# A change to a kernel

A Trainium2 kernel in raw Bass. Each change is traced through the code before it is run; then its result is given, and at the end why.

## The inputs

From the reference program:

~~~python
D_MODEL = 1024
BATCH = 1
SEQ = 256
DEPTH = 2
N_MIXERS = 4
NORM_EPS = 1e-6
Q_BLOCK = 128
ROPE_THETA = 10000.0
FFN_HIDDEN = -(-(8 * D_MODEL // 3) // 256) * 256
HEAD_DIM = 64
NSA_HEADS = D_MODEL // HEAD_DIM
NSA_GROUPS = 4
NSA_CMP_STRIDE = 16
NSA_CMP_LEN = 2 * NSA_CMP_STRIDE
NSA_CMP_HIDDEN = 4 * HEAD_DIM
NSA_SEL_LEN = 64
NSA_N_SEL = 16
NSA_N_LOCAL = 2
NSA_WINDOW = 512
NSA_IN = NSA_HEADS * HEAD_DIM + 6 * NSA_GROUPS * HEAD_DIM + 3 * NSA_HEADS
MLA_HEADS = D_MODEL // 64
MLA_Q_LORA = 3 * D_MODEL // 8
MLA_KV_LORA = D_MODEL // 4
MLA_NOPE = 64
MLA_ROPE = 32
MLA_V = 64
MLA_IN = MLA_Q_LORA + MLA_KV_LORA + MLA_ROPE
RET_HEADS = D_MODEL // 256
RET_QK = 256
RET_V = 2 * RET_QK
RET_CHUNK = 128
RET_IN = 2 * RET_HEADS * RET_QK + 2 * RET_HEADS * RET_V
SSD_INNER = 2 * D_MODEL
SSD_HEADDIM = 64
SSD_HEADS = SSD_INNER // SSD_HEADDIM
SSD_GROUPS = 4
SSD_STATE = 128
SSD_CONV = 4
SSD_CHUNK = 128
SSD_CONV_CH = SSD_INNER + 2 * SSD_GROUPS * SSD_STATE
~~~

The reference program's inputs, by name, type and shape:

~~~text
x: float32 [1, 256, 1024]
c: float32 [1, 1024]
positions: int32 [1, 256]
ada_w: float32 [2, 1024, 6144]
ada_b: float32 [2, 6144]
norm_mix: float32 [2, 1024]
norm_ffn: float32 [2, 1024]
ffn_w_in: float32 [2, 1024, 5632]
ffn_w_out: float32 [2, 2816, 1024]
nsa_w_in: float32 [1, 1024, 2608]
nsa_q_norm: float32 [1, 64]
nsa_k_norm: float32 [1, 3, 64]
nsa_cmp_pe: float32 [1, 2, 32, 64]
nsa_cmp_w1: float32 [1, 2, 2048, 256]
nsa_cmp_w2: float32 [1, 2, 256, 64]
nsa_w_out: float32 [1, 1024, 1024]
mla_w_in: float32 [1, 1024, 672]
mla_q_a_norm: float32 [1, 384]
mla_kv_a_norm: float32 [1, 256]
mla_w_q_b: float32 [1, 384, 1536]
mla_w_kv_b: float32 [1, 256, 2048]
mla_q_norm: float32 [1, 96]
mla_k_norm: float32 [1, 96]
mla_w_out: float32 [1, 1024, 1024]
ret_w_in: float32 [0, 1024, 6144]
ret_gn_w: float32 [0, 2048]
ret_w_out: float32 [0, 2048, 1024]
ssd_w_in: float32 [0, 1024, 5152]
ssd_conv_w: float32 [0, 4, 3072]
ssd_conv_b: float32 [0, 3072]
ssd_dt_bias: float32 [0, 32]
ssd_a_log: float32 [0, 32]
ssd_d: float32 [0, 32]
ssd_norm: float32 [0, 2048]
ssd_w_out: float32 [0, 2048, 1024]
~~~

## The kernel

This version passes the check below. Parts that the changes do not touch are left out, as marked.

~~~python
from contextlib import ExitStack
import numpy as np
import concourse.bass as bass
from concourse import mybir
F32 = mybir.dt.float32
F32R = mybir.dt.float32r
BF16 = mybir.dt.bfloat16
I32 = mybir.dt.int32
ACT = mybir.ActivationFunctionType
ALU = mybir.AluOpType
X = mybir.AxisListType.X
P = 128
S = 256
T = S // P
D = 1024
KD = D // P
EPS = 1e-6
MASKED = -1e30
FLOOR = -1e29
TINY = 1e-30
H = 16
DH = 64
G = 4
R = H // G
STRIDE = 16
CLEN = 32
NCMP = S // STRIDE - 1
CP = 32
# ... lines 29 to 31 left out
NG = 3 * H
QL, KVL, ROT, NOPE = 384, 256, 32, 64
DQ = NOPE + ROT
QU = R * DQ
MLA_IN = QL + KVL + ROT
FH = 2816
HU = 256
# ... lines 39 to 45 left out
AQ = D // 4
EARLY = 2
POOL_SEGS = (5, 6, 7, 8, 11)
ADA_ORDER = (3, 4, 2, 5, 6, 7, 8, 9, 10, 11)
BLOCKS = D // AQ
# ... lines 51 to 71 left out
U_KVC, U_KVS, U_KVW, U_QA, U_GATE, U_CMPK, U_QB, U_CMPV = range(8)
# ... lines 73 to 81 left out
PIECES = ((0, 1), (1, 1), (2, 2), (4, 2), (6, 2))
FIRST_PIECES = ((0, 2), (2, 2), (4, 2), (6, 2))
# ... lines 84 to 86 left out
T_H0 = _batches(len(FIRST_PIECES), "st")
# ... lines 88 to 98 left out
T_P0 = _batches(2 * H, "act", "dve")
# ... lines 100 to 103 left out
LATENTS = ((3, 2), (0, 2), (2, 1))
# ... lines 105 to 108 left out
T_P1 = _batches(H, "act", "dve")
# ... lines 110 to 116 left out
def rows_by_pe(seg):
    return sum(s not in POOL_SEGS for s in range(EARLY, seg))
def chunks_by_pe(a):
    return sum(n // KD not in POOL_SEGS for n in range(EARLY * KD, a))
def stationary_number(batch):
    return count_before(TP_EMPTIED, batch, "st")
VEC_GAIN, VEC_LAT, VEC_PE, VEC_NSA, VEC_QK = 0, 32, 37, 69, 73
N_VECS = 75
def trunk(nc, x_in, c_in, positions, ada_w, ada_b, norm_mix, norm_ffn, ffn_w_in, ffn_w_out,
# ... lines 126 to 129 left out
    with ctx:
        def sb(name, shape, dt, stack=ctx):
            return stack.enter_context(nc.sbuf_tensor(name, shape, dt))
        def sem(name):
            return ctx.enter_context(nc.semaphore(name))
# ... lines 135 to 147 left out
        scratch = sb("scratch", [P, 2 * D], F32)
        tfull = sb("tfull", [P, 2, 512], F32)
# ... lines 150 to 156 stand in the diff
        group_heads = sb("group_heads", [P, 1], F32)
        cond_b = sb("cond_b", [P, KD, 32], F32)
        vec_rows = sb("vec_rows", [P, P], F32)
# ... lines 160 to 171 left out
        nmax = sb("nmax", [P, 4, 2], F32)
# ... lines 173 to 177 left out
        nsa_gains = vec_cols[:, VEC_NSA:VEC_QK]
        qk_gain_cols = vec_cols[:, VEC_QK:N_VECS]
        lin = [ctx.enter_context(nc.psum_tensor(f"lin{n}", [P, 512], F32)) for n in range(4)]
        tp = [ctx.enter_context(nc.psum_tensor(f"tp{n}", [P, 512], F32)) for n in range(2)]
        sc = [ctx.enter_context(nc.psum_tensor(f"sc{n}", [P, 512], F32)) for n in range(2)]
        score = [sc[0], sc[1], lin[2], lin[3]]
        CMP_BANKS = [lin[2], lin[3], lin[0], lin[1]]
        first_mods = ExitStack()
        with first_mods:
            ada_first = sb("ada_first", [P, BLOCKS, 2, KD, AQ], F32, first_mods)
        nsa = ExitStack()
        with nsa:
# ... lines 190 to 208 stand in the diff
        with ffn:
            hid_hi = sb("hid_hi", [P, FK * S], F32R, ffn)
            hid_lo = sb("hid_lo", [P, FK * S], F32R, ffn)
# ... lines 212 to 230 left out
        o0 = kdup_o[:, :, :].rearrange("p t n -> p (t n)").rearrange("p (t n) -> p t n", t=T)
        q_tok_flat = q_tok[:, :, :].rearrange("p t n -> p (t n)")
# ... lines 233 to 239 stand in the diff
        hi_ready = sem("hi_ready")
        lo_ready = sem("lo_ready")
        slot_used = sem("slot_used")
# ... lines 243 to 245 left out
        tp_filled = sem("tp_filled")
        tp_empty_act = sem("tp_empty_act")
# ... lines 248 to 250 left out
        st_ready = sem("st_ready")
        ada_landed = [sem(f"ada_landed{n}") for n in range(ARING)]
        first_landed = [sem(f"first_landed{n}") for n in range(2 * BLOCKS)]
# ... lines 254 to 256 left out
        first_scaled = sem("first_scaled")
# ... lines 258 to 262 left out
        ada_biased = sem("ada_biased")
# ... lines 264 to 275 left out
        vec_landed = sem("vec_landed")
        vec_turned = sem("vec_turned")
        vec_ready = sem("vec_ready")
# ... lines 279 to 292 left out
        scored = sem("scored")
        maxed = sem("maxed")
# ... lines 295 to 298 left out
        cmp_added = sem("cmp_added")
        exped = sem("exped")
# ... lines 301 to 349 left out
        def weight_slot(b):
            s = 2 * b
            slot = raw[:, b % RING, :]
            def cut(k, c):
                return slot[:, 0:k * c].rearrange("p (k c) -> p k c", k=k)
            def columns(w, k0, k, c0, c):
                return w.rearrange("(k p) n -> p k n", p=P)[:, k0:k0 + k, c0:c0 + c]
            if s < KVW0:
                return columns(nsa_w_in[0], s, 2, 1024, D), cut(2, D)
            for which, first in ((0, CMPK0), (1, CMPV0)):
                if first <= s < first + 4:
                    return columns(nsa_cmp_w1[0, which], 4 * (s - first), 8, 0, CH), cut(8, CH)
            for first, c0 in NSA_UNITS.items():
                if first <= s < first + 4:
                    return columns(nsa_w_in[0], 2 * (s - first), 4, c0, 512), cut(4, 512)
            if s < OUT0:
                return columns(nsa_w_in[0], 0, KD, QKV, NG), cut(KD, NG)
            for first, w in ((OUT0, nsa_w_out), (OUT1, mla_w_out)):
                if first <= s < first + 8:
                    u, h = divmod(s - first, 4)
                    return columns(w[0], 2 * h, 4, 512 * u, 512), cut(4, 512)
            for layer, first in ((0, DOWN0), (1, DOWN1)):
                if first <= s < first + FK:
                    return columns(ffn_w_out[layer], s - first, 2, 0, D), cut(2, D)
            if s < INB1:
                return columns(mla_w_in[0], 2 * (s - IN1), 4, QL, KVL + ROT), cut(4, KVL + ROT)
            if s < KVB1:
                return columns(mla_w_in[0], 2 * (s - INB1), 4, 0, QL), cut(4, QL)
            if s < QB1:
                return columns(mla_w_kv_b[0], 0, 2, 512 * (s - KVB1), D), cut(2, D)
            return columns(mla_w_q_b[0], 0, 3, QU * ((s - QB1) // 2), QU), cut(3, QU)
# ... lines 381 to 386 left out
        vectors = [(VEC_GAIN + (2 * layer + j) * KD, KD, 0, P, g[layer].rearrange("(k p) -> k p", p=P))
# ... lines 388 to 403 left out
        def _(sp):
            firsts = (c_in[0], norm_mix[0], ada_b[0, 0:D], ada_b[0, D:2 * D])
            for n, src in enumerate(firsts):
# ... lines 407 to 419 stand in the diff
            def load_up(layer, first, b, i):
                load(b, i)
                j = b - first
                k0 = 4 * (j % 2)
                slot = raw[:, b % RING, :].rearrange("p (k two c) -> p k two c", k=4, two=2)
                for side in range(2):
                    c0 = at(i, HU * (j // 2), 2 * HU)
                    src = up_view[layer][:, k0:k0 + 4, side, bass.ds(c0, HU)]
                    sp.dma_start(slot[:, :, side, :], src).then_inc(landed[b % RING], 16)
# ... lines 429 to 456 left out
        def _(pool):
            steps = [0]
            def link(ins):
                steps[0] += 1
                ins.then_inc(pool_step, 1)
                pool.wait_ge(pool_step, steps[0])
# ... lines 463 to 467 left out
            def issue_bias(seg):
# ... lines 469 to 476 left out
                for j in range(4):
                    c0 = s6 * D + AQ * j
                    pool.dma_start(ada_bias[32 * j:32 * j + 1, n % 2, :],
                                   ada_b[layer:layer + 1, c0:c0 + AQ]).then_inc(bias_landed[n % 2], 16)
            link(nc.gpsimd.memset(ident[:], 0.0))
            nc.gpsimd.affine_select(out=ident[:], in_=ident[:], compare_op=ALU.not_equal, fill=1.0, base=0,
                                    pattern=[[-1, P]], channel_multiplier=1).then_inc(ident_ready, 1)
            nc.gpsimd.memset(ada_bias[:], 0.0).then_inc(bias_zero, 1)
            for n in range(ROT // 2):
                f = float(np.float32(np.float64(10000.0) ** (-2.0 * n / ROT)))
                ins = nc.gpsimd.memset(inv[:, n:n + 1], f)
            ins.then_inc(inv_ready, 1)
# ... lines 489 to 500 stand in the diff
                    base=t * P - CLEN + 1, pattern=[[0, H // 2], [-STRIDE, CP]], channel_multiplier=1)
            last.then_inc(consts, 1)
            pool.wait_ge(vec_ones, 1)
            for r0, nr, c0, nc_, src in vectors:
                pool.dma_start(vec_rows[r0:r0 + nr, c0:c0 + nc_], src).then_inc(vec_landed, 16)
            with nc.allow_non_contiguous_dma(reason="vectors laid out over partitions"):
# ... lines 507 to 513 stand in the diff
                if a + ARING < NSEG * KD:
                    if a // KD not in POOL_SEGS:
# ... lines 516 to 556 left out
        def _(act):
# ... lines 558 to 560 left out
            def link(ins):
                steps[0] += 1
                ins.then_inc(act_step, 1)
                act.wait_ge(act_step, steps[0])
# ... lines 565 to 571 left out
            def high_to(n):
                while made[0] < n:
                    high(made[0])
                    made[0] += 1
# ... lines 576 to 586 left out
            def scaled_high(batch, k0, nk, scale, shift=None):
# ... lines 588 to 593 left out
                for k in range(nk):
# ... lines 595 to 598 left out
                    else:
                        ins = nc.scalar.activation(dst, src, ACT.Identity, scale=scale[:, k:k + 1],
                                                   bias=shift[:, k:k + 1])
# ... lines 602 to 609 left out
            def high_from_tp(batch, dst):
                act.wait_ge(tp_filled, batch + 1)
                nc.scalar.activation(dst, tp[batch % 2][:], ACT.Copy).then_inc(st_high, 1)
            def output_high(batch0):
                for m, (k0, nk) in enumerate(PIECES):
                    act.wait_ge(tp_filled, batch0 + m + 1)
                    nc.scalar.activation(st_hi[:, k0:k0 + nk, :].rearrange("p k s -> p (k s)"),
                                         tp[(batch0 + m) % 2][:, 0:nk * S], ACT.Copy).then_inc(st_high, 1)
            def attention(n_items, item0, tp0, prob_b, prob_tb):
                for n in range(n_items + 2):
                    if n < n_items:
# ... lines 621 to 640 stand in the diff
                    for q in range(4):
                        s = up + 4 * u + 4 + q
                        b = s // 2
                        if q == 2 and (u > 0 or i is not None):
                            batch = tp0 + u - 1
                            act.wait_ge(tp_filled, at(i, batch + 1, 2))
                            nc.scalar.activation(hid_hi[:, bass.ds(at(i, (u - 1) * 512, 1024), 512)],
                                                 tp[batch % 2][:], ACT.Copy).then_inc(st_high, 1)
# ... lines 649 to 670 left out
                                 ACT.Silu).then_inc(cond_ready, 1)
# ... lines 672 to 680 stand in the diff
                for t in range(T):
                    bank = lin[2 * (unit % 2) + t]
# ... lines 683 to 685 left out
                    ev = nc.scalar.activation(dst[:, t, c0:c0 + n], bank[:, 0:n], ACT.Copy)
                ev.then_inc(unit_empty_act, 1)
            def blocks_high(b):
                act.wait_ge(a_full, b + 1)
                nc.scalar.activation(a_hi[:].rearrange("p m c -> p (m c)"), scratch[:],
                                     ACT.Copy).then_inc(a_high, 1)
# ... lines 692 to 706 left out
            for b in range(2):
                act.wait_ge(tp_filled, T_KVC + b + 1)
                nc.scalar.activation(kv_t[:, b, :], tp[(T_KVC + b) % 2][:], ACT.Copy).then_inc(tp_empty_act, 1)
                act.wait_ge(tp_empty_act, b + 1)
                for odd in range(2):
                    src = kv_t[64 * odd:64 * odd + 64, b, :].rearrange("p (j s) -> p j s", j=2)
                    act.dma_start(z[0:64, b, odd::2, :], src).then_inc(z_done, 16)
                    act.dma_start(z[64:128, b, odd::2, 0:S - 1], src[:, :, 1:S]).then_inc(z_done, 16)
            def keys_copied(b):
# ... lines 716 to 727 stand in the diff
                nc.scalar.activation(sc_t[:, b * 256:(b + 1) * 256], tp[batch % 2][:, 0:256],
                                     ACT.Copy).then_inc(tp_empty_act, 1)
# ... lines 730 to 736 left out
            nc.scalar.activation(gates_t[:], lin[2 * (U_GATE % 2)][0:NG, 0:S], ACT.Copy).then_inc(
# ... lines 738 to 841 left out
        def _(dve):
# ... lines 843 to 845 left out
            def link(ins):
                steps[0] += 1
                ins.then_inc(dve_step, 1)
                dve.wait_ge(dve_step, steps[0])
# ... lines 850 to 853 left out
            def low_to(n):
                while made[0] < n:
                    low(made[0])
                    made[0] += 1
# ... lines 858 to 888 left out
            def scaled_low(k0, nk):
                m = counts["scaled"]
                counts["scaled"] += 1
                counts["st"] += 1
                dve.wait_ge(st_high, counts["st"])
                nc.vector.tensor_tensor(
                    st_lo[:, k0:k0 + nk, :], tfull[:, m % 2, 0:nk * S].rearrange("p (k s) -> p k s", k=nk),
                    st_hi[:, k0:k0 + nk, :].bitcast(F32), ALU.subtract).then_inc(st_ready, 1)
# ... lines 897 to 906 left out
            def ada_biases(seg):
                n = rows_by_pe(seg)
                dve.wait_ge(ada_used, chunks_by_pe((seg + 1) * KD))
                dve.wait_ge(bias_landed[n % 2], 64 * (n // 2 + 1))
                nc.vector.tensor_tensor(ada_rows[:, seg % 3, :], sc[seg % 2][:, 0:AQ], ada_bias[:, n % 2, :],
                                        ALU.add).then_inc(ada_biased, 1)
# ... lines 913 to 930 left out
            def update_x(unit, row, n, done, first_tile=None):
                for t in range(T):
# ... lines 933 to 945 left out
                    nc.vector.tensor_tensor(xs, xs, tmp, ALU.add).then_inc(resid, 1)
# ... lines 947 to 953 stand in the diff
                    if n < n_items:
                        m = counts["item"]
# ... lines 956 to 968 stand in the diff
                    if n >= 2 * R + 2 and n % R == 2:
                        finish_step(n // R - 2)
            def feed_forward(up, down, unit0, tp0, at_start=lambda: None, at_end=lambda: None):
# ... lines 972 to 1000 left out
                low_to(down + 5)
# ... lines 1002 to 1009 stand in the diff
            nc.vector.tensor_scalar(scale_bias, scale_bias, 1.0, None, ALU.add)
            dve.wait_ge(ident_ready, 1)
            link(nc.vector.tensor_reduce(group_heads[:], ident[:].rearrange("p (g r) -> p g r", r=32)[:, :, 0],
                                         X, ALU.add))
            def block_rows(j):
                dve.wait_ge(first_summed, j + 1)
                if j > 0:
                    dve.wait_ge(first_turned, j)
                nc.vector.tensor_copy(ada_rows[:, 0, :], sc[0][:, 0:AQ])
                nc.vector.tensor_copy(ada_rows[:, 1, :], sc[1][:, 0:AQ]).then_inc(first_rowed, 1)
            def block_columns(j):
                dve.wait_ge(first_turned, j + 1)
                k = slice(2 * j, 2 * j + 2)
                nc.vector.tensor_tensor(ada_cols[:, 0, k], sc[0][:, AQ:AQ + 2], shift_bias[:, k], ALU.add)
                link(nc.vector.tensor_tensor(scale_cols[:, 0, k], sc[1][:, AQ:AQ + 2], scale_bias[:, k], ALU.add))
                nc.vector.tensor_tensor(scale_cols[:, 0, k], scale_cols[:, 0, k], first_cols[:, k],
                                        ALU.mult).then_inc(first_scaled, 1)
# ... lines 1027 to 1039 stand in the diff
            nc.vector.tensor_scalar(nsa_gains[:, 0:1], nsa_gains[:, 0:1], float(DH ** -0.5), None,
                                    ALU.mult).then_inc(scale_in_gain, 1)
            dve.wait_ge(scale_in_gain, 1)
            def normed_keys(b, c0):
                link(nc.vector.tensor_reduce(stat[:, 0, 0:T * G], sq_keys[b].rearrange(
                    "p (n d) -> p n d", d=DH), X, ALU.add))
                reciprocal_roots(T * G, [(T * G, DH)])
                src = proj[:, :, c0:c0 + G * DH].rearrange("p t (g d) -> p t g d", g=G)
                dst = kdup_o[:, b, :].rearrange("p (t g u d) -> p t g u d", t=T, g=G, u=2)
# ... lines 1049 to 1053 left out
            def blocks(b):
# ... lines 1055 to 1058 left out
                for g in range(G):
                    zg = z[:, b, g, :].rearrange("p (c m u) -> p u m c", u=2, m=CM // 2)
                    for hm in range(2):
                        src = zg[:, 0, :, hm:hm + NCMP]
# ... lines 1063 to 1071 left out
            def scaled_copy(batch, dst, gain):
                dve.wait_ge(tp_filled, batch + 1)
                nc.vector.tensor_scalar(dst, tp[batch % 2][:], gain, None, ALU.mult).then_inc(tp_empty_dve, 1)
            def normed_queries(half_of):
                c0 = half_of * D // 2
# ... lines 1077 to 1079 left out
                src = proj[:, :, c0:c0 + D // 2].rearrange("p t (h d) -> p t h d", d=DH)
                nc.vector.tensor_tensor(src, src, stat[:, 3, 0:T * 8].rearrange(
# ... lines 1082 to 1089 stand in the diff
            normed_keys(0, 1536)
            low_to(16)
# ... lines 1092 to 1101 stand in the diff
            dve.wait_ge(unit_empty_act, U_QA + 1)
            normed_queries(0)
# ... lines 1104 to 1179 left out
            def nsa_step(k):
# ... lines 1181 to 1189 left out
                nc.vector.tensor_tensor(tmp.rearrange("p (h d) -> p h d", d=DH),
                                        lin[k % 2][:].rearrange("p (h d) -> p h d", d=DH),
                                        cf.unsqueeze(2).broadcast_to([P, T * R, DH]),
                                        ALU.mult).then_inc(pv_empty, 1)
            def nsa_add(k):
# ... lines 1195 to 1198 left out
                nc.vector.tensor_tensor(og, og, tmp.rearrange("p (t n) -> p t n", t=T),
                                        ALU.add).then_inc(o_steps, 1)
                dve.wait_ge(o_steps, k + 1)
            def between_items(n):
# ... lines 1203 to 1209 stand in the diff
                nc.vector.tensor_scalar(q1_t[0:DQ, R * u + 2:R * u + 4, :].rearrange("p h s -> p (h s)"),
                                        tp[batch % 2][0:DQ, :], qk_gain_cols[0:DQ, 0:1], None,
                                        ALU.mult).then_inc(tp_empty_dve, 1)
# ... lines 1213 to 1271 left out
            def scaled_latent(c0, w, col):
                for t in range(T):
                    src = proj1[:, t, c0:c0 + w]
# ... lines 1275 to 1291 left out
            scaled_low(*LATENTS[2])
            low_to(QB1 + 1)
# ... lines 1294 to 1300 stand in the diff
                    cs_q[:, n], factor, q_gain_row[:, first:first + hw].unsqueeze(1).broadcast_to([P, T, hw]),
                    ALU.mult)
# ... lines 1303 to 1349 left out
            def mla_step(k):
# ... lines 1351 to 1356 left out
                for t in range(T):
                    ins = nc.vector.tensor_tensor(og[:, t], ps[:, t], cf[:, t * R:(t + 1) * R].unsqueeze(
                        2).broadcast_to([P, R, DH]), ALU.mult)
                ins.then_inc(pv_empty, 1)
# ... lines 1361 to 1367 stand in the diff
            update_x(U_OUT1, 0, 0, (slot_used, OUT1 + 4))
            low_to(OUT1 + 10)
# ... lines 1370 to 1377 left out
        def _(pe):
# ... lines 1379 to 1441 left out
            def x_batch(batch0, m):
                k0, nk = (FIRST_PIECES if batch0 == T_H0 else PIECES)[m]
                if k0 in (0, KD // 2):
                    next_tokens()
                transposes(batch0 + m, [scratch[:, t * D + k * P:t * D + (k + 1) * P]
                                        for k in range(k0, k0 + nk) for t in range(T)])
            def o_batch(o):
                def batch(batch0, m):
                    k0, nk = PIECES[m]
# ... lines 1451 to 1467 left out
            def ada_chunk():
                a = next_chunk[0]
                seg, kt = divmod(a, KD)
                n = a - EARLY * KD
                if kt == 0:
                    pe.wait_ge(ada_biased, rows_by_pe(seg - 1))
                    if seg == 9:
                        pe.wait_ge(ada_out, ada_at(8))
                pe.wait_ge(ada_landed[n % ARING], 16 * (n // ARING + 1))
                rows_product(seg, kt, ada_ring[:, n % ARING, :]).then_inc(ada_used, 1)
                next_chunk[0] += 1
                while next_chunk[0] // KD in POOL_SEGS:
                    next_chunk[0] += KD
            def ada_turned(seg):
                pe.wait_ge(ada_biased, rows_by_pe(seg + 1))
# ... lines 1483 to 1504 left out
            def reduce_row(seg):
                wait_acc(seg)
                acc = pool_acc[:, POOL_SEGS.index(seg) % 4, :]
                for n in range(2):
                    ins = nc.tensor.matmul(sc[n][:], ones[:], acc[:, 512 * n:512 * n + 512],
# ... lines 1510 to 1541 stand in the diff
                        nc.tensor.matmul(bank[:, lo:lo + DH], pt[:, P:2 * P], v_of(i, 0), start=True, stop=False)
                        ins = nc.tensor.matmul(bank[:, lo:lo + DH], pt[:, 2 * P:3 * P], v_of(i, 1),
                                               start=False, stop=True)
                        if r == R - 1:
                            ins.then_inc(pv_done, 1)
            def feed_forward(up, down, unit0, tp0, tp_h, at_start=lambda: None, at_end=lambda: None,
                             in_down=lambda: None):
                hid0 = stationary_number(tp0)
                wait_st = st_wait(tp_h, x_batch)
# ... lines 1551 to 1625 left out
            def block_product(j):
                if j > 0:
                    pe.wait_ge(first_scaled, j)
                for seg in (1, 0):
                    pe.wait_ge(first_landed[2 * j + seg], 16)
                    for kt in range(KD):
                        g = 32 * (kt % 4)
                        ins = nc.tensor.matmul(sc[seg][g:g + 32, 0:AQ], cond_b[:, kt, :],
                                               ada_first[:, j, seg, kt, :], start=(kt < 4), stop=(kt >= 4))
                ins.then_inc(first_summed, 1)
            def block_turned(j):
                pe.wait_ge(first_rowed, j + 1)
                for seg in (1, 0):
                    for h in range(2):
                        ins = nc.tensor.matmul(sc[seg][:, AQ + h:AQ + h + 1], ada_rows[:, seg, h * P:(h + 1) * P],
                                               group_heads[:], start=True, stop=True)
                ins.then_inc(first_turned, 1)
            def first_slot(q, unit, kts):
                s = 2 * q + unit
                pe.wait_ge(lo_ready, s + 1)
                for j in kts:
                    k = 2 * q + j
                    for t, (ah, al) in enumerate(stationary(k)):
# ... lines 1649 to 1673 stand in the diff
                unit(u, s0, KT16, CH, lambda k: [(a_hi[:, k, :], a_lo[:, k, :])], among, chunk_after)
            EACH = range(4)
            pe.wait_ge(consts, 1)
            def latent_keys(k):
                if k == 2:
                    for b in range(2):
                        c0 = 1024 + 256 * b
# ... lines 1681 to 1687 stand in the diff
                for m in range(2):
# ... lines 1689 to 1698 left out
            def compressed(b, batch, hidden_batch):
# ... lines 1700 to 1704 left out
                ins.then_inc(tp_filled, 1)
# ... lines 1706 to 1712 stand in the diff
                q, j = divmod(k, 4)
# ... lines 1714 to 1717 left out
                bank = lin[2 * (U_GATE % 2)][0:NG, 0:S]
                nc.tensor.matmul(bank, wh, st_hi[:, k, :], start=(k == 0), stop=False)
                nc.tensor.matmul(bank, wl, st_hi[:, k, :], start=False, stop=False)
# ... lines 1721 to 1727 stand in the diff
                ins = nc.tensor.transpose(tp[T_G % 2][:, t * NG:(t + 1) * NG], gates_t[:, t * P:(t + 1) * P],
                                          ident[0:NG, 0:NG])
            ins.then_inc(tp_filled, 1)
# ... lines 1731 to 1760 left out
            def compressed_values(n):
                if n == 2:
# ... lines 1763 to 1765 left out
                    for j in range(8):
# ... lines 1767 to 1769 left out
                        ins = nc.tensor.matmul(CMP_BANKS[j // 2][:, u * 256:(u + 1) * 256],
                                               probc_t[:, t, (j % 4) * P:(j % 4 + 1) * P],
                                               v_cmp[:].rearrange("p g d -> p (g d)"), start=True, stop=True)
# ... lines 1773 to 1794 stand in the diff
            unit(U_OUT0, OUT0, FOUR, 512, stationary, st_wait(T_O0, o_batch(o0)))
# ... lines 1796 to 1808 left out
            def latent_transposes(m):
                k0, nk = LATENTS[m]
# ... lines 1811 to 1881 left out
~~~

## The check

Each version is built for the chip and then run in the instruction-level simulator with its race detector on. The run must end, and the outputs must be finite and agree with the reference within bounds. A version can fail by a data race, a semaphore race, a deadlock, NaN or inf, wrong values, a read of memory that it has not written, or a refusal by the build. The simulator fills memory that was never written with NaN and refuses most reads of bytes that still belong to an earlier tile.

## Change 1, to the kernel above

~~~diff
--- before.py
+++ after.py
@@ -150,7 +150,7 @@
         ident = sb("ident", [P, P], F32)
         ident_b = sb("ident_b", [P, P], BF16)
         ones = sb("ones", [P, P], F32)
-        tri = sb("tri", [P, P], BF16)
+        tri = sb("tri", [P, 2 * P], BF16)
         cmp_mask = sb("cmp_mask", [P, T, H // 2 * CP], BF16)
         first_rows = sb("first_rows", [4 * KD, P], F32)
         first_cols = sb("first_cols", [P, 3 * KD], F32)
@@ -190,19 +190,17 @@
             proj = sb("proj", [P, T, QKV], F32, nsa)
             kdup_o = sb("kdup_o", [P, 2, T * G * 2 * DH], F32, nsa)
             q_t = sb("q_t", [P, H // 2, S], F32, nsa)
-            k_even = sb("k_even", [P, 2, G, S], F32, nsa)
+            k_pair = sb("k_pair", [P, 2, G, S], F32, nsa)
             z = sb("z", [P, 2, G, S], F32, nsa)
             a_lo = sb("a_lo", [P, CM, G * CP], F32R, nsa)
-            k_odd = sb("k_odd", [P, 2, G, S], F32, nsa)
+            prob_t = sb("prob_t", [P, 3, 3 * P], F32, nsa)
             kc_t = sb("kc_t", [P, 2, G, CP], F32, nsa)
             gates = sb("gates", [P, T, NG], F32, nsa)
             gates_t = sb("gates_t", [NG, S], F32, nsa)
             v_cmp = sb("v_cmp", [P, G, DH], F32, nsa)
             cstat = sb("cstat", [P, 3, H], F32, nsa)
-            k_t = [k_even, k_odd]
         z_flat = z[:].rearrange("p b g s -> p (b g s)")
         prob = z_flat[:, 0:9 * P].rearrange("p (b n) -> p b n", b=3)
-        prob_t = z_flat[:, 9 * P:15 * P].rearrange("p (b n) -> p b n", b=2)
         probc_t = scratch[:, 0:2 * 512].rearrange("p (b n) -> p b n", b=2)
         sc_t = z_flat[:, 3 * 512:4 * 512]
         ffn = ExitStack()
@@ -233,7 +231,7 @@
         k_tok_flat = k_tok[:, :, :, :].rearrange("p t h d -> p (t h d)")
         o1 = q_tok_flat[:, 0:T * D].rearrange("p (t n) -> p t n", t=T)
         prob1 = k_tok_flat[:, 0:9 * P].rearrange("p (b n) -> p b n", b=3)
-        prob1_t = k_tok_flat[:, 9 * P:15 * P].rearrange("p (b n) -> p b n", b=2)
+        prob1_t = k_tok_flat[:, 9 * P:18 * P].rearrange("p (b n) -> p b n", b=3)
         small_in = sem("small_in")
         x_in_done = sem("x_in_done")
         landed = [sem(f"landed{n}") for n in range(RING)]
@@ -407,13 +405,22 @@
                 sp.dma_start(first_rows[n * KD:(n + 1) * KD, :],
                              src.rearrange("(k p) -> k p", p=P)).then_inc(cond_landed, 16)
             sp.dma_start(x[:], x_in[0].rearrange("(t p) n -> p t n", p=P)).then_inc(x_in_done, 16)
-            for j in range(BLOCKS):
+            def first_block(j):
                 for seg in (1, 0):
                     c0 = seg * D + AQ * j
                     sp.dma_start(ada_first[:, j, seg], ada_w[0].rearrange("(k p) n -> p k n", p=P)[
                         :, :, c0:c0 + AQ]).then_inc(first_landed[2 * j + seg], 16)
-                src, dst = weight_slot(j)
-                sp.dma_start(dst, src).then_inc(landed[j], 16)
+            def first_weights(b):
+                src, dst = weight_slot(b)
+                sp.dma_start(dst, src).then_inc(landed[b], 16)
+            first_block(0)
+            first_block(1)
+            first_weights(0)
+            first_block(2)
+            first_weights(1)
+            first_block(3)
+            first_weights(2)
+            first_weights(3)
             def load(b, i=None):
                 if b >= RING or i is not None:
                     sp.wait_ge(lo_ready, at(i, 2 * (b - RING) + 2, 8))
@@ -489,12 +496,11 @@
             nc.gpsimd.memset(ones[:], 1.0)
             nc.gpsimd.memset(ident_b[:], 0.0)
             nc.gpsimd.memset(tri[:], 0.0)
-            nc.gpsimd.memset(v_cmp[:], 0.0)
             link(nc.gpsimd.memset(cmp_mask[:], 0.0))
             nc.gpsimd.affine_select(out=ident_b[:], in_=ident_b[:], compare_op=ALU.not_equal, fill=1.0, base=0,
                                     pattern=[[-1, P]], channel_multiplier=1)
-            nc.gpsimd.affine_select(out=tri[:], in_=tri[:], compare_op=ALU.is_ge, fill=MASKED,
-                                    base=0, pattern=[[-1, P]], channel_multiplier=1)
+            nc.gpsimd.affine_select(out=tri[:, P:2 * P], in_=tri[:, P:2 * P], compare_op=ALU.is_ge,
+                                    fill=-MASKED, base=0, pattern=[[-1, P]], channel_multiplier=1)
             for t in range(T):
                 last = nc.gpsimd.affine_select(
                     out=cmp_mask[:, t, :], in_=cmp_mask[:, t, :], compare_op=ALU.is_ge, fill=MASKED,
@@ -507,7 +513,7 @@
                 for dst, src in smalls:
                     pool.dma_start(dst, src).then_inc(small_in, 16)
             pool.wait_ge(bias_zero, 1)
-            pool.wait_ge(first_landed[2 * BLOCKS - 4], 16)
+            pool.wait_ge(landed[2], 16)
             for a in range(EARLY * KD, EARLY * KD + ARING):
                 issue(a)
             def issue_next(a):
@@ -621,20 +627,18 @@
                         m = item0 + n
                         step, r = divmod(n, R)
                         act.wait_ge(maxed, m + 1)
-                        if n >= 3:
-                            act.wait_ge(tp_filled, tp0 + n - 2)
                         for t in range(T):
                             w = (t + 1) * P
                             c0 = t * P
                             e = nc.scalar.activation(
-                                prob_b[:, n % 3, c0:c0 + w], score[n % 4][:, c0:c0 + w], ACT.Exp,
-                                bias=nmax[:, n % 4, t:t + 1],
+                                prob_b[:, n % 3, c0:c0 + w], prob_b[:, n % 3, c0:c0 + w], ACT.Exp,
+                                bias=nmax[:, n % 4, t:t + 1], scale=-1.0,
                                 accum_out=sums[:, step % 4, t * R + r:t * R + r + 1])
                         e.then_inc(exped, 1)
                     if n >= 2 and TP_EMPTIED[tp0 + n - 2] == "act":
                         b = tp0 + n - 2
                         act.wait_ge(tp_filled, b + 1)
-                        nc.scalar.activation(prob_tb[:, (n - 2) % 2, 0:3 * P], tp[b % 2][:, 0:3 * P],
+                        nc.scalar.activation(prob_tb[:, (n - 2) % 3, 0:3 * P], tp[b % 2][:, 0:3 * P],
                                              ACT.Copy).then_inc(tp_empty_act, 1)
             def feed_forward(up, down, unit0, tp0):
                 def unit(u, i=None):
@@ -672,9 +676,9 @@
             squares_of_x(0, 0)
             squares_of_x(0, 1)
             for m, (k0, nk) in enumerate(FIRST_PIECES):
-                high_to(2 * m + 2)
                 act.wait_ge(first_scaled, m + 1)
                 scaled_high(T_H0 + m, k0, nk, scale_cols[:, 0, k0:k0 + nk], ada_cols[:, 0, k0:k0 + nk])
+                high_to(2 * m + 2)
             def empty_unit(unit, s_end, dst, c0, n, sq=None, ahead=4):
                 high_to(s_end + ahead)
                 unit_done(s_end)
@@ -716,12 +720,9 @@
                 for m in range(2):
                     batch = T_K + 2 * b + m
                     act.wait_ge(tp_filled, batch + 1)
-                    for u in range(2):
-                        half_p = slice(64 * u, 64 * u + 64)
-                        ev = nc.scalar.activation(
-                            k_t[u][half_p, b, 2 * m:2 * m + 2, :].rearrange("p g s -> p (g s)"),
-                            tp[batch % 2][half_p, :], ACT.Copy, scale=nsa_gains[half_p, 2 + b:3 + b])
-                    ev.then_inc(tp_empty_act, 1)
+                    nc.scalar.activation(
+                        k_pair[:, b, 2 * m:2 * m + 2, :].rearrange("p g s -> p (g s)"),
+                        tp[batch % 2][:], ACT.Copy, scale=nsa_gains[:, 2 + b:3 + b]).then_inc(tp_empty_act, 1)
             def hidden_copied(b):
                 batch = (T_SCK, T_SCV)[b]
                 act.wait_ge(tp_filled, batch + 1)
@@ -947,7 +948,7 @@
             def group_norm(src, n_cols, groups, width, squares_buf):
                 link(nc.vector.tensor_tensor(squares_buf, src, src, ALU.mult))
                 return nc.vector.tensor_reduce(stat[:, 0, n_cols:n_cols + groups], squares_buf, X, ALU.add)
-            def attention(n_items, tp0, prob_tb, emit_step, finish_step=lambda k: None,
+            def attention(n_items, item0, tp0, prob_b, prob_tb, emit_step, finish_step=lambda k: None,
                           before=lambda n: None):
                 for n in range(n_items + R + 3):
                     before(n)
@@ -956,13 +957,19 @@
                         counts["item"] += 1
                         dve.wait_ge(scored, m + 1)
                         bank = score[n % 4]
-                        nc.vector.tensor_reduce(nmax[:, n % 4, 0:1], bank[:, 0:P], X, ALU.max, negate=True)
-                        nc.vector.tensor_reduce(nmax[:, n % 4, 1:2], bank[:, P:3 * P], X, ALU.max,
-                                                negate=True).then_inc(maxed, 1)
+                        if n >= 3:
+                            dve.wait_ge(tp_filled, tp0 + n - 2)
+                        for t in range(T):
+                            w = (t + 1) * P
+                            ins = nc.vector.tensor_tensor_reduce(
+                                prob_b[:, n % 3, t * P:t * P + w], bank[:, t * P:t * P + w],
+                                tri[:, 2 * P - w:2 * P], 1.0, -MASKED, ALU.add, ALU.min,
+                                nmax[:, n % 4, t:t + 1])
+                        ins.then_inc(maxed, 1)
                     if 2 <= n < n_items + 2 and TP_EMPTIED[tp0 + n - 2] == "dve":
                         b = tp0 + n - 2
                         dve.wait_ge(tp_filled, b + 1)
-                        nc.vector.tensor_copy(prob_tb[:, (n - 2) % 2, 0:3 * P],
+                        nc.vector.tensor_copy(prob_tb[:, (n - 2) % 3, 0:3 * P],
                                               tp[b % 2][:, 0:3 * P]).then_inc(tp_empty_dve, 1)
                     if n >= 2 * R and n % R == 0:
                         emit_step(n // R - 2)
@@ -1002,8 +1009,6 @@
                 counts["st"] = st0 + FU - 1
                 low_from_tp(tp0 + FU - 1, hid_hi[:, (FU - 1) * 512:FU * 512], hid_lo[:, (FU - 1) * 512:FU * 512])
             nc.vector.memset(vec_rows[:], 1.0).then_inc(vec_ones, 1)
-            nc.vector.memset(kc_t[64:128, 0], 0.0)
-            nc.vector.memset(kc_t[0:64, 1], 0.0)
             dve.wait_ge(cond_ready, 1)
             link(nc.vector.tensor_copy(first_cols[:], lin[2][:, KD:4 * KD]))
             shift_bias, scale_bias = first_cols[:, KD:2 * KD], first_cols[:, 2 * KD:3 * KD]
@@ -1027,13 +1032,17 @@
             normalise_x()
             block_rows(0)
             block_columns(0)
-            for m, (k0, nk) in enumerate(FIRST_PIECES):
-                low_to(2 * m + 1)
-                scaled_low(k0, nk)
-                low_to(2 * m + 2)
-                if m + 1 < BLOCKS:
-                    block_rows(m + 1)
-                    block_columns(m + 1)
+            block_rows(1)
+            scaled_low(*FIRST_PIECES[0])
+            block_columns(1)
+            low_to(2)
+            scaled_low(*FIRST_PIECES[1])
+            for j in (2, 3):
+                block_rows(j)
+                low_to(2 * j)
+                block_columns(j)
+                scaled_low(*FIRST_PIECES[j])
+            low_to(10)
             dve.wait_ge(vec_turned, 1)
             nc.vector.tensor_copy(vec_cols[:], sc[0][:, AQ + 2:AQ + 2 + N_VECS]).then_inc(vec_ready, 1)
             dve.wait_ge(vec_ready, 1)
@@ -1082,8 +1091,9 @@
                     "p (t h) -> p t h", t=T).unsqueeze(3).broadcast_to([P, T, 8, DH]),
                     ALU.mult).then_inc(xn_ready, 1)
             dve.wait_ge(first_summed, BLOCKS)
-            nc.vector.memset(k_even[64:128], 0.0)
-            nc.vector.memset(k_odd[0:64], 0.0)
+            nc.vector.memset(kc_t[64:128, 0], 0.0)
+            nc.vector.memset(kc_t[0:64, 1], 0.0)
+            nc.vector.memset(v_cmp[:], 0.0)
             link(nc.vector.memset(scratch[:], 0.0))
             low_to(12)
             dve.wait_ge(unit_empty_act, 2)
@@ -1092,10 +1102,10 @@
             blocks(0)
             dve.wait_ge(unit_empty_act, 3)
             normed_keys(1, 2048)
-            ada_biases(2)
             low_to(CMPK0)
             blocks_low()
             low_to(QB0)
+            ada_biases(2)
             low_to(QB0 + 2)
             blocks(1)
             low_to(QB0 + 4)
@@ -1203,7 +1213,7 @@
                 compressed_output(n)
                 if n % R == 1 and R <= n < 5 * R:
                     low_to(OUT0 + n // R)
-            attention(2 * H, T_P0, prob_t, nsa_step, nsa_add, between_items)
+            attention(2 * H, 0, T_P0, prob, prob_t, nsa_step, nsa_add, between_items)
             def odd_heads(u):
                 batch = T_Q1 + 2 * u + 1
                 dve.wait_ge(tp_filled, batch + 1)
@@ -1294,7 +1304,7 @@
             sin, cos = cs[:, 0], cs[:, 1]
             hw = ROT // 2
             dve.wait_ge(trig_done, 1)
-            link(nc.vector.tensor_scalar(qk_gain_cols[:, 0:1], qk_gain_cols[:, 0:1], float(DQ ** -0.5), None,
+            link(nc.vector.tensor_scalar(qk_gain_cols[:, 0:1], qk_gain_cols[:, 0:1], -float(DQ ** -0.5), None,
                                          ALU.mult))
             for n, (factor, first) in enumerate(((cos, 0), (sin, hw), (sin, 0), (cos, hw))):
                 ins = nc.vector.tensor_tensor(
@@ -1361,7 +1371,7 @@
             def output_weights(n):
                 if n % R == 1 and n < H:
                     low_to(OUT1 + n // R + 1)
-            attention(H, T_P1, prob1_t, mla_step, before=output_weights)
+            attention(H, 2 * H, T_P1, prob1, prob1_t, mla_step, before=output_weights)
             output_low(T_O1)
             low_to(OUT1 + 8)
             modulation(3, 10)
@@ -1510,32 +1520,34 @@
                                            start=True, stop=True)
                 ins.then_inc(ada_red, 1)
             def attention(n_items, item0, tp0, step0, q_of, k_of, v_of, prob_b, prob_tb,
-                          before=lambda n: None):
-                for n in range(n_items + 3):
+                          before=lambda n: None, abreast=1):
+                def scores(n0):
+                    items = range(n0, n0 + abreast)
+                    if n0 + abreast > 4:
+                        pe.wait_ge(exped, item0 + n0 + abreast - 4)
+                    for t in range(T):
+                        w = (t + 1) * P
+                        for n in items:
+                            ins = nc.tensor.matmul(score[n % 4][:, t * P:t * P + w], q_of(n, t),
+                                                   k_of(n, t + 1), start=True, stop=True)
+                            if t == T - 1:
+                                ins.then_inc(scored, 1)
+                for n in range(n_items + 4):
                     before(n)
-                    if n < n_items:
-                        if n >= 4:
-                            pe.wait_ge(exped, item0 + n - 3)
-                        bank = score[n % 4]
-                        for t in range(T):
-                            w = (t + 1) * P
-                            nc.tensor.matmul(bank[:, t * P:t * P + w], q_of(n, t), k_of(n, t + 1),
-                                             start=True, stop=False)
-                            ins = nc.tensor.matmul(bank[:, 2 * t * P:(2 * t + 1) * P], ident_b[:], tri[:],
-                                                   start=False, stop=True)
-                        ins.then_inc(scored, 1)
+                    if n < n_items and n % abreast == 0:
+                        scores(n)
                     if 2 <= n < n_items + 2:
                         i = n - 2
                         pe.wait_ge(exped, item0 + i + 1)
                         transposes(tp0 + i, [prob_b[:, i % 3, j * P:(j + 1) * P] for j in range(3)])
-                    if n >= 3:
-                        i = n - 3
+                    if n >= 4:
+                        i = n - 4
                         step, r = divmod(i, R)
                         pe.wait_ge(*emptied(tp0 + i))
                         if r == 0 and step >= 2:
                             pe.wait_ge(pv_empty, step0 + step - 1)
                         bank = lin[step % 2]
-                        pt = prob_tb[:, i % 2, :]
+                        pt = prob_tb[:, i % 3, :]
                         nc.tensor.matmul(bank[:, r * DH:(r + 1) * DH], pt[:, 0:P], v_of(i, 0),
                                          start=True, stop=True)
                         lo = (R + r) * DH
@@ -1649,25 +1661,28 @@
                         ins = three(lin[2 * unit + t][:], ah, al, w_hi[:, s % RING, 512 * j:512 * j + 512],
                                     w_lo[:, s % RING, 512 * j:512 * j + 512], k == 0, k == KD - 1)
                 return ins
+            def first_pair(q, between=lambda: None):
+                pe.wait_ge(st_ready, stationary_number(T_H0) + q + 1)
+                if q + 2 < BLOCKS:
+                    x_batch(T_H0, q + 2)
+                first_slot(q, 0, (0, 1)).then_inc(slot_used, 1)
+                between()
+                first_slot(q, 1, (0, 1)).then_inc(slot_used, 1)
             block_product(0)
             x_batch(T_H0, 0)
             x_batch(T_H0, 1)
             block_turned(0)
-            for q in range(BLOCKS):
-                pe.wait_ge(st_ready, stationary_number(T_H0) + q + 1)
-                if q + 2 < BLOCKS:
-                    x_batch(T_H0, q + 2)
-                first_slot(q, 0, (0, 1)).then_inc(slot_used, 1)
-                if q + 1 < BLOCKS:
-                    block_product(q + 1)
-                    first_slot(q, 1, (0,))
-                    block_turned(q + 1)
-                else:
-                    pe.wait_ge(first_scaled, BLOCKS)
-                    pe.wait_ge(vec_landed, 16 * len(vectors))
-                    nc.tensor.transpose(sc[0][:, AQ + 2:AQ + 2 + P], vec_rows[:], ident[:]).then_inc(vec_turned, 1)
-                    first_slot(q, 1, (0,))
-                first_slot(q, 1, (1,)).then_inc(slot_used, 1)
+            block_product(1)
+            block_turned(1)
+            first_pair(0)
+            block_product(2)
+            first_pair(1, lambda: block_turned(2))
+            block_product(3)
+            first_pair(2, lambda: block_turned(3))
+            first_pair(3)
+            pe.wait_ge(first_scaled, BLOCKS)
+            pe.wait_ge(vec_landed, 16 * len(vectors))
+            nc.tensor.transpose(sc[0][:, AQ + 2:AQ + 2 + P], vec_rows[:], ident[:]).then_inc(vec_turned, 1)
             KT16 = [[0, 1, 2, 3], [4, 5, 6, 7], [8, 9, 10, 11], [12, 13, 14, 15]]
             def compress(b, u, s0, among=None, chunk_after=()):
                 pe.wait_ge(a_ready, b + 1)
@@ -1681,7 +1696,6 @@
                         transposes(T_KVC + b, [proj[:, t, c0 + P * j:c0 + P * (j + 1)]
                                                for j in range(2) for t in range(T)])
             unit(U_KVW, KVW0, FOUR, 512, stationary, latent_keys, EACH)
-            ada_chunk()
             ada_chunk()
             def transposed_keys(b):
                 next_tokens()
@@ -1706,7 +1720,6 @@
             transposed_keys(0)
             unit(U_QA, QA0, FOUR, 512, stationary, None, EACH)
             ada_chunk()
-            ada_chunk()
             transposed_keys(1)
             wait_unit(U_GATE)
             for k in range(KD):
@@ -1721,7 +1734,9 @@
                 ins = nc.tensor.matmul(bank, wh, st_lo[:, k, :], start=False, stop=(k == KD - 1))
                 if j == 3:
                     ins.then_inc(slot_used, 1)
+            ada_chunk()
             compress(0, U_CMPK, CMPK0, None, EACH)
+            ada_chunk()
             wait_tp(T_G)
             pe.wait_ge(unit_empty_act, U_GATE + 1)
             for t in range(T):
@@ -1773,22 +1788,24 @@
                         if u == 1:
                             ins.then_inc(cmp_pv, 1)
                 if n in (2, 3):
-                    pe.wait_ge(cmp_added, n - 1 if n == 2 else 4)
+                    pe.wait_ge(cmp_added, 2 if n == 2 else 4)
             def item_head(n):
                 step, r = divmod(n, R)
                 g, b = divmod(step, 2)
                 return g, b, R * g + r
             def nsa_q(n, t):
                 g, b, h = item_head(n)
-                return q_t[:, h // 2, t * P:(t + 1) * P]
+                u = 64 * (h % 2)
+                return q_t[u:u + 64, h // 2, t * P:(t + 1) * P]
             def nsa_k(n, tiles):
                 g, b, h = item_head(n)
-                return k_t[h % 2][:, b, g, 0:tiles * P]
+                u = 64 * (h % 2)
+                return k_pair[u:u + 64, b, g, 0:tiles * P]
             def nsa_v(n, t):
                 g, b, h = item_head(n)
                 c0 = 1792 + 512 * b + g * DH
                 return proj[:, t, c0:c0 + DH]
-            attention(2 * H, 0, T_P0, 0, nsa_q, nsa_k, nsa_v, prob, prob_t, compressed_values)
+            attention(2 * H, 0, T_P0, 0, nsa_q, nsa_k, nsa_v, prob, prob_t, compressed_values, 2)
             pe.wait_ge(o_steps, 8)
             for m in range(2):
                 o_batch(o0)(T_O0, m)
~~~

### Trace

1. Hunks in order.
- `tri` grows to [P, 2P] BF16.
- `k_even`/`k_odd` become `k_pair`; `prob_t` becomes its own [P, 3, 3P] tensor; `prob1_t` takes `k_tok_flat[:, 9*P:18*P]`.
- SP: weight blocks are interleaved with `first_block`.
- Pool: `v_cmp` memset is removed; `tri` is built with fill `-MASKED` in its right half; the early wait becomes `landed[2]`.
- ACT attention: the `tp_filled` wait is removed; Exp runs in place on `prob_b` with `scale=-1.0`; `prob_tb` index becomes mod 3. ACT prologue: `high_to` is moved. ACT keys: one copy per batch.
- DVE attention: `tensor_tensor_reduce` replaces the two maxima and writes `prob_b`, with the `tp_filled` wait. DVE start: memsets are moved and the block loop reordered. `ada_biases(2)` moves later.
- DVE calls pass `prob`/`prob1`; the MLA q gain becomes `-float(DQ ** -0.5)`.
- PE attention: no mask matmul, scores two abreast for NSA, PV lags by 4.
- PE prologue: `first_pair`; two `ada_chunk` calls are placed differently; the `cmp_added` wait becomes 2 at n = 2; `nsa_q`/`nsa_k` take 64-partition halves.

2. Space. Removed: one of two [2, 4, 256] F32 tensors, 8192 bytes per partition. Added: `prob_t` 3·384·4 = 4608, and `tri` 256. The sum of the tensor sizes falls. `k_tok_flat` has T·16·96 = 3072 columns if it holds 16 heads of DQ = 96; its allocation is left out. 18P = 2304 would fit.

3. Mask. `tri[:]` is zeroed, then the `link` on the `cmp_mask` memset precedes the select. The select keeps 0 where p − j ≥ 0 and puts +1e30 elsewhere in columns 128..255. For t = 0, w = 128, the slice is `tri[:, 128:256]`, the triangle. For t = 1, w = 256, it is `tri[:, 0:256]`, zeros then triangle, against `bank[:, 128:384]`. Shapes agree with `prob_b[:, n % 3, 128:384]`. The one PSUM input is within the Trainium skill's limit of one PSUM tensor input for a VectorE instruction (the PSUM page); `tri` is in SBUF.

4. What does the new arithmetic need from the bank? The DVE forms y = bank + tri and nmax = min(y, 1e30). The ACT forms exp(−y + nmax), following the skill's ScalarE page: func(scale·in + bias). For a masked entry, y ≈ 1e30, so the result is 0. For an allowed entry it is exp(−bank + min bank). This is softmax of −bank. It is the wanted softmax only if the bank holds the negated score.
- Formerly the bank held the score itself: the mask was −1e30, `ALU.max` with `negate=True` gave −max, and Exp used the default scale.
- So a sign must now enter on either q or k for each user of `attention`.

5. MLA. `qk_gain_cols[:, 0:1]` is multiplied by `-float(DQ ** -0.5)`, and q1 is copied with `tp[...], qk_gain_cols[0:DQ, 0:1]`. One sign enters there, so the bank holds −s and the result is softmax(s). This closes for the printed copy.

6. NSA. Where does its sign enter?
- q gain: `nsa_gains[:, 0:1]` is still multiplied by `float(DH ** -0.5)`, and no hunk changes that line. It is positive.
- k gain: the new copy into `k_pair` uses `scale=nsa_gains[:, 2 + b:3 + b]`, the same gain columns as before, with no negation.
- `nsa_q` and `nsa_k` only slice. The score matmul is a plain product with `start=True`.
- `normed_keys`, `scaled_copy` and the `vectors` list are not in the diff; since the old version's formula needed +s from those same lines, they deliver +s now.

Hence the NSA bank still holds +s. Take a row with scores 2 and 0: y = (2, 0), nmax = 0, exps are e^−2 and 1. The reference has 1 and e^−2. The weights are inverted. All 32 items, selected and window branches, are affected. The exponent is at most 0, so no inf appears, and the sum is at least 1, so no NaN arises from division. The result is finite and wrong.

7. Could this be met after an ordering failure? Attention slots on DVE: item n waits `tp_filled` at `tp0 + n - 2`, i.e. batch for item n−3 done, before it rewrites `prob_b[n % 3]`. PE makes that batch at its trip n−1, which needs exped for item n−3. No cycle. ACT reads `prob_b` only after `maxed`, so removing its own wait is covered.

8. Score banks. PE at n0 = 4 waits exped 2 and rewrites banks 0 and 1, last read for items 0 and 1: covered. n0 = 30 waits exped 28 and rewrites the banks of items 26 and 27: covered. MLA with abreast 1 waits exped n−3, as before.
- Do concurrent row tiles share a bank? Even n uses partitions 0..63 and banks 0, 2; odd n uses 64..127 and banks 1, 3. Each bank always sees one row tile of scores, which meets the PSUM page's warning about different row tiles.

9. `prob_tb` ring of 3. The evacuation of item i follows the transposes at PE trip i+2; PV of item i−3 ran at trip i+1, earlier on PE, whose matmuls the TensorE page says complete in program order. Closed. PV of the last item, 31, is at n = 35, inside `range(n_items + 4)`. `emit_step` for step k at DVE n = 4k+8 needs PV of item 4k+3 at PE trip 4k+7, which needs only earlier DVE work.

10. `cmp_added`: at n = 2 PE needs 2 for lin[2] and lin[3], because both are overwritten by `scores(2)`. Whether `compressed_output` has made two additions before DVE waits for `scored` 3 is left out, so a deadlock there is neither shown nor excluded.

11. Prologue. `block_product(1)` waits `first_scaled` 1, so sc[0] and sc[1] are free. `block_rows(1)` waits `first_turned` 1 before it rewrites `ada_rows`. PE `first_pair(0)` needs lo_ready 1 and 2, made by `low_to(2)` after `block_columns(1)`, which needs `block_turned(1)`, issued earlier. ACT makes high 0 and 1 after `scaled_high` 0. For j = 2, `block_rows(2)` needs `block_product(2)`, after `first_pair(0)`; `low_to(4)` needs ACT's `high_to(4)` after `scaled_high` 1. j = 3 repeats this. No cycle.

12. Moved memsets. `v_cmp` and the halves of `kc_t` are now zeroed on DVE after `first_summed`, ahead of the compressed work on that engine. `k_pair` needs no zeros: both halves are written by a full 128-partition copy. The ada chunk moves keep four calls in all; the chunk counts inside `unit` are left out.

13. Weighing. The missing negation in NSA is certain on every schedule and alters the first mixer's output for any non-constant scores. The only competitor is the unprinted `cmp_added` pacing, which is merely possible. The forecast is finite outputs that disagree with the reference.

Verdict before the run: it gives wrong values (chance of passing: 4 in 100).

### Result

The version failed with a data race.

~~~text
PsumBankConflict: PSUM bank conflict (core 0): DVE READ(sc0) and the earlier PE WRITE(sc0) both use PSUM bank 6, partitions 0-31, and nothing orders them: the earlier instruction is PE instruction #207 and engine DVE is only synchronized with PE instructions through #194.
Prior Instruction I-3756 :  PE Matmult wait:S[ada_landed0]>=16 out=[dt.float32@sc0_set:[[512, 32], [1, 256]]] in=[dt.float32@ada_ring_set:[[3072, 128], [1, 256]], dt.float32@cond_b_set:[[256, 128], [1, 32]]] start_tensor_calc=True stop_tensor_calc=False tile_size=(128, 32) tile_position=(0, 0) 
Current Instruction I-1958 : DVE TensorCopy wait:S[vec_turned]>=1 out=[dt.float32@vec_cols_set:[[75, 128], [1, 75]]] in=[dt.float32@sc0_set+258:[[512, 128], [1, 75]]]  update:S[vec_ready]++1
~~~

## Trying a fix

The message sets DVE's `tensor_copy` of `sc[0]` at columns 258 on into `vec_cols` against PE #207, an `ada_chunk` matmul of segment 2 into `sc[0]`. DVE knows PE only through #194, likely the `vec_turned` transpose. For segment 2 the chunk waits on `rows_by_pe(1)`, zero, and on `ada_landed0`, so only `lo_ready` in `U_KVW` can hold it back. The change's `low_to(10)` releases slots 8 and 9 before the copy; formerly `low_to(8)` preceded it. One repair releases the eight slots that `first_pair(3)` needs, and the ninth only after the copy; the later `low_to(12)` does that. No extra semaphore is needed. Step 6's missing NSA sign is a second fault: negating both key gain columns mends it, whereas the query gain likely also feeds compressed scores.

~~~diff
--- before.py
+++ after.py
@@ -1043,8 +1043,9 @@
                 block_columns(j)
                 scaled_low(*FIRST_PIECES[j])
-            low_to(10)
+            low_to(8)
             dve.wait_ge(vec_turned, 1)
             nc.vector.tensor_copy(vec_cols[:], sc[0][:, AQ + 2:AQ + 2 + N_VECS]).then_inc(vec_ready, 1)
             dve.wait_ge(vec_ready, 1)
+            nc.vector.tensor_scalar(nsa_gains[:, 2:4], nsa_gains[:, 2:4], -1.0, None, ALU.mult)
             nc.vector.tensor_scalar(nsa_gains[:, 0:1], nsa_gains[:, 0:1], float(DH ** -0.5), None,
                                     ALU.mult).then_inc(scale_in_gain, 1)
~~~

PE cannot pass slot 8 until DVE has copied `vec_cols`, and `first_pair(3)` still gets its eight slots, so the conflict closes without a cycle. The negation precedes the key copies through `scale_in_gain`, `normed_keys` and the transposes. Risks are a left-out reader of gain columns 2 and 3, the unprinted pacing behind `cmp_added` 2, and a further race hidden by the early stop. A pass is somewhat likelier than not. Chance of passing: 62 in 100.

The patched version passed the check.

The run confirms that the patched order passes the check, though not on a chip. Both edits ran together, so neither is proven alone. `low_to(8)` cures the fault at its source and gives up only the low parts of slots 8 and 9 ahead of the copy; `low_to(10)` placed below `dve.wait_ge(vec_ready, 1)` should also keep the order, but it was not run. "Likely" marks what the try guessed of left-out lines, the compressed scores' use of the query gain among them. The try also rests on the left-out bodies of `unit` and `low`: that `unit` waits for `lo_ready` 9 before its first chunk in `U_KVW`, and that `low` raises `lo_ready` slot by slot, is read from their use and not from printed lines.

## Why change 1 failed

The Trainium skill's PSUM page makes bank × quadrant the unit: disjoint columns still collide, with `PSUM_COLLISION` and wrong reads. A chip is exposed whenever the two accesses overlap in time. Before the change, the copy stood between `low_to(8)` and `low_to(12)`, so `lo_ready` ordered it. The second rule: a softmax formed as exp(min y − y) needs the score to reach y with its sign turned an odd number of times, wherever that is done; the patch does it once, in the key gains.

The trace in hindsight. Step 11 checked the prologue for cycles and stopped before the vector copy; it never asked who next writes `sc[0]`. Step 12 counted the chunk calls ("keep four calls in all") and left the chunks inside `unit` unexamined, though `EACH`, the empty `rows_by_pe(1)` wait and the new `low_to(10)` above `dve.wait_ge(vec_turned, 1)` were printed.

Step 13 is therefore false in naming the `cmp_added` pacing as the only competitor, and in ranking wrong values first: the checker stopped at the unordered access, before any output was compared. The pass also shows that the `cmp_added` wait of step 10 does not deadlock in the patched version.

Step 6's sign fault follows from the printed lines, and the patched version, which multiplies `nsa_gains[:, 2:4]` by -1.0, agrees with the reference. The wrong values alone were not run.

To carry over. When a change moves work ahead of a PSUM read, list which later writer of that bank was held back only by a semaphore which that work increments, and evaluate the writer's own wait with real numbers, since a threshold of 0 guards nothing.
